# A change to a kernel

A Trainium2 kernel in raw Bass. Each change is traced through the code before it is run; then its result is given, and at the end why.

## The inputs

From the reference program:

~~~python
D_MODEL = 1024
BATCH = 1
SEQ = 256
DEPTH = 2
N_HEADS = 16
HEAD_DIM = 64
N_KV_HEADS = 4
ROT_DIM = HEAD_DIM // 4
ROPE_THETA = 500000.0
MOBA_BLOCK = 256
MOBA_TOPK = 3
MOBA_QCHUNK = 32
WINDOW = 128
D_FF = 2816
CONV_W = 3
N_A = DEPTH // 2
N_B = DEPTH - N_A
EPS = 1e-6
NEG = -1e30
DEPTH_2 = 1
N_MIXERS = 4
CHUNK = 64
CONV_K = 5
PLE_DIM = 256
GDN_QK_HEADS = 8
GDN_V_HEADS = 16
GDN_HEAD_DIM = 128
GDN_KEY_WIDTH = GDN_QK_HEADS * GDN_HEAD_DIM
GDN_VAL_WIDTH = GDN_V_HEADS * GDN_HEAD_DIM
GDN_CONV_CH = 2 * GDN_KEY_WIDTH + GDN_VAL_WIDTH
GDN_IN = GDN_CONV_CH + GDN_VAL_WIDTH + 4 * GDN_V_HEADS
M2_D_INNER = 2 * D_MODEL
M2_HEAD_DIM = 64
M2_HEADS = M2_D_INNER // M2_HEAD_DIM
M2_GROUPS = 4
M2_HEADS_PER_GROUP = M2_HEADS // M2_GROUPS
M2_STATE = 128
M2_CONV_CH = M2_D_INNER + 2 * M2_GROUPS * M2_STATE
M2_IN = M2_D_INNER + M2_CONV_CH + 2 * M2_HEADS
HG_EXPAND = 128
HG_HEADS = D_MODEL // HG_EXPAND
HG_WIDTH = HG_HEADS * HG_EXPAND
HG_IN = 5 * HG_WIDTH
GLA_HEADS = 4
def setup_inputs(seed=0):
    out = dict(first_inputs(seed))
    for name, value in second_inputs(seed + 1).items():
        if name != "x":
            out[name + "_2"] = value
    return out
def setup_inputs(seed=0):
    import zlib
    import numpy as np
    out = dict(_drawn_inputs(seed))
    spreads = {}
    factors = {'attn_norm': 8.0,
     'kv_norm': 7.343,
     'sinks_b': 33.605,
     'ffn_norm': 3.127,
     'conv_b': 5.176,
     'gdn_norm_w_2': 16.321,
     'moe_b_group_2': 64.0,
     'moe_b_router_2': 21.67}
    for name, (base, spread) in spreads.items():
        noise = np.random.default_rng([zlib.crc32(name.encode()), seed]).standard_normal(out[name].shape)
        drawn = base * np.exp(spread * noise) if base else spread * noise
        out[name] = jnp.asarray(drawn.astype(out[name].dtype))
    for name, factor in factors.items():
        out[name] = (out[name] * factor).astype(out[name].dtype)
    return out
~~~

## The kernel

This version passes the check below. Parts that the changes do not touch are left out, as marked.

~~~python
from contextlib import ExitStack
import numpy as np
import concourse.bass as bass
from concourse import mybir
F32 = mybir.dt.float32
BF16 = mybir.dt.bfloat16
I32 = mybir.dt.int32
ALU = mybir.AluOpType
ACT = mybir.ActivationFunctionType
AX = mybir.AxisListType
P = 128
T = 256
TT = T // P
D = 1024
KT = D // P
HD = 64
ROT = 16
FF = 2816
FT = FF // P
GH = 8
GV = 16
EXPERTS = 32
HID = 256
GROUPS = 4
SLOT = 8 * 1024
UNIT = 2 * 1024
EPS = 1e-6
LN_EPS = 1e-5
ALPHA = 2.0 ** 0.25
NEG = -1e30
LEVELS = (2, 4, 8, 16, 32, 64)
CAP = 64
PAIRS = EXPERTS // 2
TWO_PI = 6.283185307179586
MAGIC = 12582912.0
def level_mask(s):
    r = np.arange(P)
    same = (r[:, None] // (2 * s)) == (r[None, :] // (2 * s))
    return (same & ((r[:, None] // s) % 2 == 1) & ((r[None, :] // s) % 2 == 0)).astype(np.float32)
def constant_columns():
    r = np.arange(P)
    le = (r[:, None] <= r[None, :]).astype(np.float32)
    neg_above = np.where(r[None, :] > r[:, None], NEG, 0.0)
    neg_below = np.where(r[None, :] <= r[:, None], NEG, 0.0)
# ... lines 45 to 61 stand in the diff
        "place": np.broadcast_to(np.arange(CAP), (P, CAP)),
        "place_col": (r % CAP)[:, None],
    }
    return {k: np.ascontiguousarray(v, dtype=np.float32) for k, v in parts.items()}
def constant_slices():
    at, out = 0, {}
    for k, v in constant_columns().items():
        out[k] = (at, at + v.shape[1])
        at += v.shape[1]
    return out, at
class Chain:
    def __init__(self, eng, sem):
        self.eng, self.sem = eng, sem
        self.base, self.start, self.per, self.k = 0, 0, 0, 0
    def loop(self, per):
        self.base, self.per, self.k = self.start + self.k, per, per
    def iteration(self, i):
        assert self.k == self.per, (self.k, self.per)
        self.start, self.k = self.base + self.per * i, 0
    def end(self, n, fewer=0):
        assert self.k == self.per - fewer, (self.k, self.per)
        self.start, self.k = self.base + n * self.per - fewer, 0
    def __call__(self, ins):
        self.k += 1
        ins.then_inc(self.sem, 1)
        self.eng.wait_ge(self.sem, self.start + self.k)
def in_pairs(eng, n, body):
    m = 2 * ((n - 1) // 2)
    if m:
        with eng.Fori(0, m, 2) as i:
            body(i, 0, True)
            body(i + 1, 1, True)
    for j in range(m, n):
        body(j, j % 2, j < n - 1)
def build(nc, a, consts, comb_dram, out, last=9):
    ctx = ExitStack()
    with ctx:
        def sb(name, shape, dt=F32):
            return ctx.enter_context(nc.sbuf_tensor(name, shape, dt))
        def sem(name):
            return ctx.enter_context(nc.semaphore(name))
        where, n_const = constant_slices()
        cst = sb("cst", [P, n_const])
        def const(name):
            lo, hi = where[name]
            return cst[:, lo:hi]
        ident, ones = const("ident"), const("ones")
        class Arena:
# ... lines 110 to 113 left out
            def take(self, *shape):
                n = int(np.prod(shape))
                ap = self.mem[:, self.at:self.at + n]
                self.at += n
                assert self.at <= self.words, (self.at, self.words)
                names = "abcd"[:len(shape)]
                if len(shape) > 1:
                    ap = ap.rearrange(f"p ({' '.join(names)}) -> p {' '.join(names)}",
                                      **dict(zip(names[1:], shape[1:])))
                return ap
        W = sb("W", [P, 2, SLOT])
        xres = sb("xres", [P, TT, D])
# ... lines 126 to 135 left out
        pos_i = sb("pos_i", [P, TT], I32)
        pos_f = sb("pos_f", [P, TT])
        ang = sb("ang", [P, 4, TT, ROT // 2])
        cos16 = sb("cos16", [P, TT, ROT])
        sin16 = sb("sin16", [P, TT, ROT])
# ... lines 141 to 144 left out
        rows = work.take(7, P)[0:96]
        AW = 448
        st = work.take(2, TT, AW)
        rt = work.take(2, TT, 6, ROT)
        qT = work.take(2, T)
        kT = work.take(T)
# ... lines 151 to 155 left out
        PT = work.take(2, 384)
# ... lines 157 to 235 left out
        wb = ctx.enter_context(nc.psum_tensor("wb", [P, 4, 512], F32))
        all_acc = [acc[:, b, :] for b in range(4)]
        def bcast(ap, axis, n):
            x = ap.unsqueeze(axis)
            shape = list(x.shape)
            shape[axis] = n
            return x.to_broadcast(shape)
        s_const, s_x, s_rows, s_vec, s_pos = (sem(n) for n in ("const", "x_in", "rows_in", "vec_in", "pos_in"))
        s_zero = sem("zeros_set")
        dve_chain, act_chain, pool_chain = sem("dve_chain"), sem("act_chain"), sem("pool_chain")
# ... lines 246 to 275 left out
        for l, (n, pairs) in enumerate(((8, 1), (4, 2))):
# ... lines 277 to 280 left out
            att.append(Stage(f"att{l}", n, 3 + l, 1, counts, att[0] if l else None))
# ... lines 282 to 290 left out
            g.scored = sem("att_scored") if first else att[0].scored
# ... lines 292 to 301 left out
        for name, n in (("ffn0", FT // 2), ("ffn1", FT // 2), ("moe", EXPERTS)):
            counts = {"up": 2, "first": 4, "conv": 2, "silu": 2, "act": 2, "used": 1}
            ffn.append(Stage(name, n, 2, 2 if name == "moe" else 1, counts, ffn[-1] if ffn else None))
# ... lines 305 to 334 left out
                                      "output", "output_ready", "output_rms", "output_gated",
                                      "output_transposed", "OT_ready"))
        s_wout = [sem(f"w_out_loaded{s}") for s in range(2)]
        s_mixed = sem("gdn_output_projected")
        s_added, s_lnroot, s_lnvar = sem("ln_input_ready"), sem("ln_root"), sem("ln_var")
        s_small = sem("small_weights_in")
        rt_pe, rt_dve, rt_act = sem("router_tensor"), sem("router_vector"), sem("router_scalar")
        RT_LOGITS, RT_COUNTED, RT_TRANSPOSED = 1, 2, 3
        RT_GROUP_SHIFTED, RT_PAIR_DIFFERENCE, RT_COMB, RT_CHOSEN, RT_PLACES = 1, 2, 3, 4, 5
        RT_GROUP_EXP, RT_PAIR_EXP = 1, 2
        s_most, s_combT, s_comb_out = (sem(f"router_{n}") for n in ("most_ready", "combT_ready", "comb_stored"))
        s_moe_done = sem("experts_done")
        (r_sel, r_gath, r_xa, r_xd, r_up, r_silu, r_act, r_turned, r_aR, r_down, r_selout, r_ya, r_yd) = (
            sem(f"routed_{n}") for n in ("sel_in_ready", "gathered", "xg_ready_act", "xg_ready_dve", "up", "silu",
                                         "act", "act_transposed", "aR_ready", "down", "sel_out_ready",
                                         "y_ready_act", "y_ready_dve"))
        r_front = [sem(f"routed_front_loaded{s}") for s in range(2)]
        r_back = [sem(f"routed_back_loaded{s}") for s in range(2)]
        ple_pe, ple_act, s_wpe, s_prod = (sem(f"ple_{n}") for n in ("tensor", "scalar", "weights_in", "result"))
        def view(s, unit, shape):
            n = shape[0] * shape[1]
            return W[:, s, unit:unit + n].rearrange("p (a b) -> p a b", a=shape[0])
        def w_gate(s):
            return view(s, 0, (KT, 256))
        def w_up(s):
            return view(s, UNIT, (KT, 256))
        def w_down(s):
            return view(s, 2 * UNIT, (2, D))
        def w_both(s, x):
            return W[:, s, 2 * x * UNIT:(2 * x + 2) * UNIT].rearrange("p (h k c) -> p k h c", h=2, k=KT)
        def w_down_of(s):
            return wd_odd if s else wd_even
        def w_z(s):
            return view(s, 2 * UNIT, (KT, 256))
        def w_out(s):
            return view(s, 0, (8, D))
        def w_heads(l, s):
            return view(s, 0, (KT, 384 if l == 0 else 448))
        def w_o(l, s):
            return view(s, KT * 448, (l + 1, D))
        order = [att[0], ffn[0], att[1], ffn[1], ffn[2]]
# ... lines 376 to 381 stand in the diff
            def stage(k, g, fronts, fronts_before, per, load_front, load_back):
                for j in range(2):
                    if k:
                        prev = order[k - 1]
                        sp.wait_ge(prev.used, prev.before["used"] + prev.n - (prev.n - 1 - j) % 2)
                    load_front(j, j)
                    load_back(j, j)
                def later(i, s, _more):
                    sp.wait_ge(fronts, fronts_before + per * (i + 1))
                    load_front(i + 2, s)
                    sp.wait_ge(g.used, g.before["used"] + i + 1)
                    load_back(i + 2, s)
                in_pairs(sp, g.n - 2, later)
            def heads(l):
                g = att[l]
                w = a["w_qkv_a"][0] if l == 0 else a["w_q_b"][0]
                wo = a["w_o_a"][0] if l == 0 else a["w_o_b"][0]
                hw = 128 if l == 0 else 256
                def front(i, s):
                    dst = w_heads(l, s)
                    src = w.rearrange("(k p) c -> p k c", p=P)
                    if l == 0:
                        for part in range(3):
                            sp.dma_start(dst[:, :, part * P:(part + 1) * P],
                                         src[:, :, bass.ds(i * P + part * D, P)])\
                                .then_inc(g.front_in[s], 16)
                    else:
                        kv = a["w_kv_b"].rearrange("(k p) c -> p k c", p=P)
                        sp.dma_start(dst[:, :, 0:256], src[:, :, bass.ds(i * 256, 256)])\
                            .then_inc(g.front_in[s], 16)
                        for c in range(2):
                            sp.dma_start(dst[:, :, 256 + c * HD:256 + (c + 1) * HD],
                                         kv[:, :, bass.ds(i * HD, HD)]).then_inc(g.front_in[s], 16)
                        sp.dma_start(dst[:, :, 384:448], kv[:, :, bass.ds(i * HD + 256, HD)])\
                            .then_inc(g.front_in[s], 16)
                def back(i, s):
                    sp.dma_start(w_o(l, s), wo[bass.ds(i * hw, hw), :].rearrange("(f p) n -> p f n", p=P))\
                        .then_inc(g.back_in[s], 16)
                return front, back
            def feed(l):
# ... lines 422 to 441 left out
            if last >= 6:
                w_in = a["gdn_w_in_2"][0].rearrange("(k p) c -> p k c", p=P)
                def gfront(i, s):
                    for half, lo in ((0, 0), (1, D)):
                        sp.dma_start(w_gate(s)[:, :, half * P:(half + 1) * P], w_in[:, :, bass.ds(i * P + lo, P)])\
# ... lines 447 to 547 left out
            else:
# ... lines 549 to 552 left out
                sp.dma_start(out.rearrange("a (t p) n -> p (a t) n", p=P), xres[:]).then_inc(s_out, 16)
                sp.wait_ge(s_out, 16)
        @block.tensor
        def _(pe):
            pe.wait_ge(s_const, 16)
            pe.wait_ge(s_rows, ROW_LOADS * 16)
            for n, r in enumerate(ROW_TILES):
                ins = pe.transpose(wb[:, n // 4, (n % 4) * 128:(n % 4) * 128 + r], rows[0:r, n, :],
# ... lines 561 to 572 left out
            def clear_acc(c):
# ... lines 574 to 577 left out
                for b in range(4):
                    pe.matmul(all_acc[b], zeros[:, 0:P], zeros[:], start=True, stop=False, skip_group_check=True)
            def heads(l, c):
                g = att[l]
                kcol, vcol = g.pairs * P, g.pairs * P + P
                def proj(i, s, q):
                    t, half = q // 2, q % 2
                    if q == 0:
                        if not isinstance(i, int) or i > 0:
                            pe.wait_ge(g.copied, g.before["copied"] + i)
                        g.front_loaded(pe, i, s)
                    w = w_heads(l, s)
                    for k in range(4 * half, 4 * half + 4):
                        tok = slice(t * P, (t + 1) * P)
                        if l == 0:
                            ins = pe.matmul(wb[:, t, 0:384], hT[:, k, tok], w[:, k, :],
                                            start=k == 0, stop=k == KT - 1)
                        else:
                            ins = pe.matmul(wb[:, t, 0:256], hT[:, k, tok], w[:, k, 0:256],
                                            start=k == 0, stop=k == KT - 1)
                    if l == 1 and half == 1:
                        for k in range(KT):
                            ins = pe.matmul(wb[:, t, 256:448], hkT[:, k, tok], w[:, k, 256:448],
                                            start=k == 0, stop=k == KT - 1)
                    if q == 3:
                        ins.then_inc(g.proj, 1)
                def body(i, s, more):
                    chunks = list(range(4)) if more else []
                    def fill():
                        if chunks:
                            proj(i + 1, 1 - s, chunks.pop(0))
                    pe.wait_ge(g.roped, g.before["roped"] + i + 1)
                    for p in range(g.pairs):
                        for t in range(TT):
                            pe.transpose(wb[:, 2, (2 * p + t) * P:(2 * p + t + 1) * P],
                                         st[:, s, t, p * P:(p + 1) * P], ident)
                    for t in range(TT):
                        ins = pe.transpose(wb[:, 3, t * P:(t + 1) * P], st[:, s, t, kcol:kcol + P], ident)
                    ins.then_inc(g.heads_transposed, 1)
                    fill()
                    for p in range(g.pairs):
                        m = g.pairs * i + p
                        if p == 0:
                            pe.wait_ge(g.qT_ready, g.before["qT_ready"] + i + 1)
# ... lines 622 to 631 stand in the diff
                        for h in range(2):
                            pe.transpose(wb[:, 2 + h, 0:P], PR[:, h, 0:P], ident)
                            pe.transpose(wb[:, 2 + h, P:2 * P], PR[:, h, 129:257], ident)
                            ins = pe.transpose(wb[:, 2 + h, 2 * P:3 * P], PR[:, h, 257:385], ident)
                        ins.then_inc(g.probs_transposed, 1)
# ... lines 637 to 649 stand in the diff
                    pe.wait_ge(g.oT_ready, g.before["oT_ready"] + g.pairs * (i + 1))
                    g.back_loaded(pe, i, s)
                    for f in range(g.pairs):
                        for t in range(TT):
                            for n in range(2):
                                ins = pe.matmul(all_acc[2 * t + n], oT[:, f, t * P:(t + 1) * P],
                                                w_o(l, s)[:, f, n * 512:(n + 1) * 512],
                                                start=False, stop=False, skip_group_check=True)
                    ins.then_inc(g.used, 1)
                pe.wait_ge(s_hT, 4 * (c + 1) + (4 if l else 0))
                pe.wait_ge(s_hTa, 4 * (c + 1) + (4 if l else 0))
                for q in range(4):
                    proj(0, 0, q)
                clear_acc(c)
                in_pairs(pe, g.n, body)
            def feed(k, c):
                g = ffn[k]
                def up(i, s):
                    g.front_loaded(pe, i, s)
                    for f in range(2):
                        bank = 2 * s + f
                        for half, w in enumerate((w_gate(s), w_up(s))):
                            for kt in range(KT):
                                ins = pe.matmul(wb[:, bank, half * T:(half + 1) * T],
                                                w[:, kt, f * P:(f + 1) * P], hT[:, kt, :],
                                                start=kt == 0, stop=kt == KT - 1)
                        ins.then_inc(g.up, 1)
                def body(i, s, more):
                    if more:
                        up(i + 1, 1 - s)
                    g.back_loaded(pe, i, s)
                    for f in range(2):
                        pe.wait_ge(g.act, g.before["act"] + 2 * i + f + 1)
                        for t in range(TT):
                            for n in range(2):
                                ins = pe.matmul(all_acc[2 * t + n], aT[:, s, f, t * P:(t + 1) * P],
                                                w_down(s)[:, f, n * 512:(n + 1) * 512],
                                                start=False, stop=False, skip_group_check=True)
                    ins.then_inc(g.used if k < 2 or more else s_moe_done, 1)
                if k < 2:
# ... lines 690 to 697 left out
            def transpose_res(c, need):
                pe.wait_ge(s_xres, 2 * need)
                for b in range(4):
                    for j in range(2):
                        for t in range(TT):
                            ins = pe.transpose(wb[:, b, (2 * j + t) * P:(2 * j + t + 1) * P],
                                               xres[:, t, (2 * b + j) * P:(2 * b + j + 1) * P], ident)
# ... lines 705 to 708 left out
            def delta_rule():
# ... lines 710 to 714 left out
                pe.wait_ge(s_small, 16 * SMALL_LOADS)
# ... lines 716 to 721 left out
                for t in range(TT):
# ... lines 723 to 725 left out
                    ins = pe.matmul(acc[:, 1, 64 + t * 32:64 + (t + 1) * 32], ones,
# ... lines 727 to 749 left out
                def norms_and_sums(i):
                    pe.wait_ge(gd.sq, i + 1)
                    pe.matmul(wb[:, 3, :], ones, sq[:].rearrange("p a b -> p (a b)"), start=True, stop=True)\
                        .then_inc(gd.ss, 1)
                    pe.wait_ge(gd.silu, 4 * (i + 1))
                    for d in range(2):
                        pe.wait_ge(gd.gu, 2 * i + d + 1)
                        pe.matmul(wb[:, d, :], ones, gU[:, d].rearrange("p t v c -> p (t v c)"),
# ... lines 758 to 779 left out
                early = 3
                def body(i, s, more):
                    chunks = list(range(early, 12)) if more else []
# ... lines 783 to 855 left out
                    if more:
                        first_inverse(i + 1)
                        if further:
                            for q in range(early):
# ... lines 860 to 873 left out
                for q in range(early):
# ... lines 875 to 894 left out
            def route():
# ... lines 896 to 900 left out
                for t in range(TT):
                    for tile in range(t + 1):
                        pe.matmul(acc[:, 2, t * EXPERTS:(t + 1) * EXPERTS], const("le") if tile == t else ones,
                                  chosen[:, tile, :], start=tile == 0, stop=tile == t)
                for tile in range(TT):
                    ins = pe.matmul(acc[:, 2, TT * EXPERTS:(TT + 1) * EXPERTS], ones, chosen[:, tile, :],
# ... lines 907 to 914 left out
            def routed():
                def gather(j, half):
                    for k in range(4 * half, 4 * half + 4):
                        for t in range(TT):
                            ins = pe.matmul(wb[:, half, (k % 4) * P:(k % 4 + 1) * P],
                                            xres[:, t, k * P:(k + 1) * P],
# ... lines 921 to 923 left out
                def body(j, s, more):
# ... lines 925 to 954 left out
                    for h, ready in enumerate((r_ya, r_yd)):
                        pe.wait_ge(ready, j + 1)
                        for t in range(TT):
                            ins = pe.matmul(all_acc[2 * t + h], sel_out[:, t * P:(t + 1) * P],
                                            yR[:, h * 512:(h + 1) * 512],
                                            start=False, stop=False, skip_group_check=True)
# ... lines 961 to 969 left out
            if last >= 2:
                transpose_norm(1)
                feed(0, 1)
            if last >= 3:
                transpose_norm(2)
                heads(1, 2)
            if last >= 4:
                transpose_norm(3)
                feed(1, 3)
            if last >= 6:
                transpose_res(0, 5)
                delta_rule()
            if last >= 8:
                transpose_res(1, 6)
                experts()
                route()
                with pe.If(pe.value_load(most_i[0:1, 0:1]) < CAP + 1):
                    routed()
                with pe.Else():
                    feed(2, 6)
            if last >= 9:
                for k in range(2):
                    for t in range(TT):
                        ins = pe.transpose(wb[:, 0, (2 * k + t) * P:(2 * k + t + 1) * P],
                                           pt_in[:, t, k * P:(k + 1) * P], ident)
                ins.then_inc(ple_pe, 1)
                pe.wait_ge(ple_act, 1)
                transpose_res(2, 7)
                hT_plain(2)
                pe.wait_ge(s_wpe, 48)
                for t in range(TT):
                    for n in range(2):
                        for k in range(KT):
                            pe.matmul(all_acc[2 * t + n], hT[:, k, t * P:(t + 1) * P],
                                      W[:, 0, k * D + n * 512:k * D + (n + 1) * 512],
                                      start=k == 0, stop=k == KT - 1)
                        for k in range(2):
                            ins = pe.matmul(wb[:, 2 * t + n, :], pT[:, k, t * P:(t + 1) * P],
                                            view(1, 0, (2, D))[:, k, n * 512:(n + 1) * 512],
                                            start=k == 0, stop=k == 1)
# ... lines 1010 to 1015 stand in the diff
            act.activation(cos16[:, :, 0:8], ang[:, 0], ACT.Sin, scale=0.5).then_inc(s_sin, 1)
            def squares(c, normalise=True):
                act.wait_ge(s_xres, 2 * c) if c else act.wait_ge(s_x, 16)
                if c:
                    act.wait_ge(s_trn, 4 * c)
                for t in range(TT):
                    act.activation(xn[:, t, :], xres[:, t, :], ACT.Square, accum_out=ss[:, t:t + 1])\
                        .then_inc(s_sum, 1)
                act.wait_ge(s_ms, c + 1)
                act.activation(rstd[:], ss[:], ACT.Sqrt).then_inc(s_root, 1)
                if not normalise:
                    return
                act.wait_ge(s_rstd, c + 1)
                act.activation(xn[:, 1, :], xres[:, 1, :], ACT.Copy, scale=rstd[:, 1:2]).then_inc(s_xn, 1)
            def evac_norm(c, gains):
                act.wait_ge(s_cols, 1)
                for b in (1, 3):
                    act.wait_ge(s_trn, 4 * c + b + 1)
                    for k in (2 * b, 2 * b + 1):
                        for dst, base in gains:
                            act.activation(dst[:, k, :], wb[:, b, k % 2 * T:(k % 2 + 1) * T], ACT.Copy,
                                           scale=cols[:, 0, base + k:base + k + 1]).then_inc(s_hTa, 1)
            def heads(l):
                g = att[l]
                width = 384 if l == 0 else 448
                def body(i, s, more):
                    act.wait_ge(g.proj, g.before["proj"] + i + 1)
                    act.activation(st[:, s, :, 0:width], wb[:, 0:2, 0:width], ACT.Copy).then_inc(g.copied, 1)
                    act.wait_ge(g.heads_transposed, g.before["heads_transposed"] + i + 1)
                    act.activation(qT[:, 0:g.pairs, :], wb[:, 2, 0:g.pairs * T].rearrange("p (a b) -> p a b", b=T),
                                   ACT.Copy, scale=HD ** -0.5).then_inc(g.qT_ready, 1)
                    for p in range(g.pairs):
                        m = g.pairs * i + p
                        act.wait_ge(g.max_ready, g.before["max_ready"] + 2 * (m + 1))
                        w0 = 128 + l
                        for h in range(2):
                            for q, (lo, hi) in enumerate(((0, w0), (129, 385 + l))):
                                act.activation(PR[:, h, lo:hi], SM[:, h, lo:hi], ACT.Exp, bias=nm[:, q, h:h + 1],
                                               accum_out=rs[:, h, q:q + 1]).then_inc(g.exped, 1)
                        act.wait_ge(g.probs_transposed, g.before["probs_transposed"] + m + 1)
                        act.activation(PT[:, 0, :], wb[:, 2, 0:384], ACT.Copy).then_inc(g.pt_ready_act, 1)
# ... lines 1057 to 1059 left out
            def feed(l):
                g = ffn[l]
                w2, bias = cols[:, 2 + 2 * l, 0:2 * FT], cols[:, 2 + 2 * l, 2 * FT:4 * FT]
                def body(i, s, more):
                    for f in range(2):
                        act.wait_ge(g.up, g.before["up"] + 2 * i + f + 1)
                        for half in range(2):
                            col = 2 * i + f + half * FT
# ... lines 1068 to 1080 left out
            def delta_rule():
# ... lines 1082 to 1084 left out
                act.wait_ge(s_small, 16 * SMALL_LOADS)
                act.activation(alog[:], alog[:], ACT.Exp).then_inc(gd.gates_exp, 1)
                act.wait_ge(gd.gates_exp, 3)
                act.activation(gate_in[:, 5], gate_in[:, 3], ACT.Ln, bias=ones[:, 0:1]).then_inc(gd.gates_exp, 1)
# ... lines 1089 to 1127 left out
                def norms(i):
                    act.wait_ge(gd.ss, i + 1)
                    link(act.activation(lnq[:], wb[:, 3, :].rearrange("p (a b) -> p a b", a=2), ACT.Ln, scale=0.25,
                                        bias=const("eps")))
# ... lines 1132 to 1152 left out
                def body(i, s, more):
# ... lines 1154 to 1174 left out
                    link(act.activation(osl[:], oss[:], ACT.Ln, scale=1.0 / P, bias=const("eps")))
# ... lines 1176 to 1263 left out
        def _(dve):
            link = Chain(dve, dve_chain)
            dve.memset(zeros[:], 0.0).then_inc(s_zero, 1)
            dve.wait_ge(s_const, 16)
            dve.wait_ge(s_pos, 16)
            link(dve.tensor_copy(pos_f[:], pos_i[:]))
            link(dve.tensor_tensor(ang[:, 0], bcast(pos_f[:], 2, 8), bcast(const("freq"), 1, TT), ALU.mult))
# ... lines 1271 to 1285 left out
            def rms(c):
                dve.wait_ge(s_sum, 2 * (c + 1))
                dve.tensor_scalar(ss[:], ss[:], 1.0 / D, EPS, ALU.mult, ALU.add).then_inc(s_ms, 1)
# ... lines 1289 to 1291 left out
                dve.tensor_scalar(xn[:, 0, :], xres[:, 0, :], rstd[:, 0:1], None, ALU.mult).then_inc(s_xn, 1)
# ... lines 1293 to 1300 left out
            def add_acc(c, g):
                dve.wait_ge(g.used, g.before["used"] + g.n)
                for t in range(TT):
                    dve.tensor_tensor(xres[:, t, :].rearrange("p (n c) -> p n c", n=2), acc[:, 2 * t:2 * t + 2, :],
                                      xres[:, t, :].rearrange("p (n c) -> p n c", n=2), ALU.add)\
                        .then_inc(s_xres, 1)
            def heads(l):
# ... lines 1308 to 1311 left out
                def body(i, s, more):
                    link.iteration(i)
                    dve.wait_ge(g.copied, g.before["copied"] + i + 1)
                    sv = st[:, s, :, 0:nh * HD].rearrange("p t (h e) -> p t h e", e=HD)
                    c16, s16 = bcast(cos16[:], 2, nh), bcast(sin16[:], 2, nh)
                    link(dve.tensor_tensor(rt[:, 0, :, 0:nh, :], sv[:, :, :, 0:ROT], c16, ALU.mult))
                    link(dve.tensor_tensor(rt[:, 1, :, 0:nh, 0:8], sv[:, :, :, 8:16], s16[:, :, :, 0:8], ALU.mult))
                    link(dve.tensor_tensor(rt[:, 1, :, 0:nh, 8:16], sv[:, :, :, 0:8], s16[:, :, :, 8:16], ALU.mult))
                    dve.tensor_tensor(sv[:, :, :, 0:ROT], rt[:, 0, :, 0:nh, :], rt[:, 1, :, 0:nh, :], ALU.add)\
                        .then_inc(g.roped, 1)
                    dve.wait_ge(g.heads_transposed, g.before["heads_transposed"] + i + 1)
                    dve.tensor_copy(kT[:], wb[:, 3, 0:T]).then_inc(g.kT_ready, 1)
                    for p in range(g.pairs):
# ... lines 1325 to 1332 left out
                        for q, (lo, hi) in enumerate(((0, 128 + l), (129, 385 + l))):
                            dve.tensor_reduce(nm[:, q, :], SM[:, :, lo:hi], AX.X, ALU.max, negate=True)\
# ... lines 1335 to 1337 left out
                        for h in range(2):
                            for q, (lo, hi) in enumerate(((0, 128), (129, 385))):
                                dve.tensor_scalar(PR[:, h, lo:hi], PR[:, h, lo:hi], rr[:, h, q:q + 1], None,
                                                  ALU.mult).then_inc(g.normed, 1)
                        dve.wait_ge(g.probs_transposed, g.before["probs_transposed"] + m + 1)
                        dve.tensor_copy(PT[:, 1, :], wb[:, 3, 0:384]).then_inc(g.pt_ready_dve, 1)
# ... lines 1344 to 1346 left out
            def feed(l):
                g = ffn[l]
                taps = [cols[:, 1 + 2 * l, j * 2 * FT:(j + 1) * 2 * FT] for j in range(2)]
                def body(i, s, more):
                    link.iteration(i)
                    for f in range(2):
                        dve.wait_ge(g.first, g.before["first"] + 4 * i + 2 * f + 2)
                        for half in range(2):
                            col = 2 * i + f + half * FT
# ... lines 1356 to 1373 left out
            def final_norm():
                dve.wait_ge(s_sum, 2 * 5)
                dve.tensor_scalar(ss[:], ss[:], 1.0 / D, EPS, ALU.mult, ALU.add).then_inc(s_ms, 1)
                dve.wait_ge(s_root, 5)
                link(dve.reciprocal(rstd[:], rstd[:]))
                for t in range(TT):
                    dve.scalar_tensor_tensor(xres[:, t, :], xres[:, t, :], rstd[:, t:t + 1], gain[:], ALU.mult,
# ... lines 1381 to 1386 left out
            def pairs_at(ap, i, lo, hi, step):
                x = ap[:].rearrange("p t d h -> p (t d) h")[:, lo:hi:step, bass.ds(2 * i, 2)]
                return bcast(x, 3, P)
            def delta_rule():
                dve.wait_ge(gd.gates_in, 1)
                dve.wait_ge(s_small, 16 * SMALL_LOADS)
# ... lines 1393 to 1412 left out
                def taps(i, tile):
                    u = wb[:, tile // 2, tile % 2 * T:(tile % 2 + 1) * T]
                    c = cq[:, tile, :]
                    for n, (j, dst, src) in enumerate(((0, slice(2, T), slice(0, T - 2)),
                                                       (1, slice(1, T), slice(0, T - 1)),
                                                       (3, slice(0, T - 1), slice(1, T)),
                                                       (4, slice(0, T - 2), slice(2, T)))):
                        row = 5 if j < 3 else 6
                        ins = dve.scalar_tensor_tensor(c[:, dst], u[:, src],
# ... lines 1422 to 1533 left out
            def layernorm(c, done, count, inc):
                dve.wait_ge(done, count)
                for t in range(TT):
                    x2 = xres[:, t, :].rearrange("p (n c) -> p n c", n=2)
# ... lines 1538 to 1541 left out
                for t in range(TT):
                    dve.wait_ge(s_added, 2 * c + t + 1)
                    for n in range(2):
                        link(dve.bn_stats(bst[:, t, n, :], xres[:, t, n * 512:(n + 1) * 512]))
# ... lines 1546 to 1553 left out
                for t in range(TT):
                    link(dve.tensor_scalar(xres[:, t, :], xres[:, t, :], mv[:, t, 0:1], lrs[:, t:t + 1],
                                           ALU.subtract, ALU.mult))
                    link(dve.tensor_tensor(xres[:, t, :], xres[:, t, :], gain[:], ALU.mult))
                    dve.tensor_tensor(xres[:, t, :], xres[:, t, :], offset[:], ALU.add).then_inc(s_xres, 1)
# ... lines 1559 to 1635 left out
                    link.loop(2)
                    in_pairs(dve, g.n, body)
                    link.end(g.n)
            rms(0)
            evac_norm(0, [(hT, 0)])
            heads(0)
            add_acc(0, att[0])
            if last >= 2:
                rms(1)
                evac_norm(1, [(hT, 24)])
                feed(0)
                add_acc(1, ffn[0])
            if last >= 3:
                dve.wait_ge(s_vec, VEC_LOADS * 16)
                rms(2)
                evac_norm(2, [(hT, 8), (hkT, 16)])
                heads(1)
                add_acc(2, att[1])
            if last >= 4:
                rms(3)
                evac_norm(3, [(hT, 32)])
                feed(1)
                add_acc(3, ffn[1])
            if last >= 5:
                final_norm()
            if last >= 6:
                evac_plain(0)
                delta_rule()
                layernorm(0, s_mixed, 2, 12)
            if last >= 8:
                evac_plain(1)
                route()
                experts()
                layernorm(1, s_moe_done, 1, 14)
            if last >= 9:
                evac_plain(2)
                for t in range(TT):
                    dve.wait_ge(ple_act, t + 2)
                    x2 = xn[:, t, :].rearrange("p (n c) -> p n c", n=2)
                    link(dve.tensor_tensor(x2, x2, wb[:, 2 * t:2 * t + 2, :], ALU.mult))
# ... lines 1676 to 1697 stand in the diff
                pool.dma_start(dst, src.to_broadcast([P, src.shape[1]])).then_inc(s_vec, 16)
            small = [(dtb[:], a["gdn_dt_bias_2"].rearrange("a z h -> a (z h)").to_broadcast([P, 2 * GV])),
                     (alog[:], a["gdn_a_log_2"].rearrange("a z h -> a (z h)").to_broadcast([P, 2 * GV])),
                     (nwh[:], a["gdn_norm_w_2"].to_broadcast([P, P])),
                     (wab[:], a["gdn_w_in_2"][0].rearrange("(k p) c -> p k c", p=P)[:, :, 6 * D:6 * D + 64]),
                     (wr[:, :, 0:4], a["moe_w_group_2"][0].rearrange("(k p) c -> p k c", p=P)),
                     (wr[:, :, 4:36], a["moe_w_router_2"][0].rearrange("(k p) c -> p k c", p=P)),
# ... lines 1705 to 1710 stand in the diff
            if last < 6:
                return
            pool.wait_ge(gd.gates_ready, 1)
            def heads_of(ap, i, d):
                return bcast(ap[:, :, d, bass.ds(2 * i, 2)], 3, P)
            def wide(ap):
                return bcast(bcast(ap, 1, 2), 1, TT)
            def sums(i):
                for d, m in ((0, const("le")), (1, const("ge"))):
                    if not isinstance(i, int) or i > 0:
                        pool.wait_ge(gd.row, 2 * i)
                        pool.wait_ge(gd.expo, 2 * i)
                    pool.tensor_tensor(gU[:, d], wide(m), heads_of(gG, i, d), ALU.mult).then_inc(gd.gu, 1)
                    pool.tensor_tensor(LG[:, d], wide(const("lim")[:, d * P:(d + 1) * P]), heads_of(gC, i, d),
                                       ALU.subtract).then_inc(gd.lgr, 1)
            def decays(i):
                for d in range(2):
                    pool.wait_ge(gd.decay, 2 * i + d + 1)
                    pool.tensor_tensor(DB[:, d], DM[:, d], heads_of(gB, i, d), ALU.mult).then_inc(gd.db, 1)
            def quarters(i):
                for d in range(2):
                    pool.wait_ge(gd.am, 2 * i + d + 1)
                    pool.tensor_tensor(GI[:, d].rearrange("p t v c -> p (t v) c"),
                                       AM[:, d].rearrange("p t v c -> p (t v) c"),
                                       bcast(const("first")[:, d * P:(d + 1) * P], 1, 4), ALU.mult)\
                        .then_inc(gd.n1, 1)
            def first_inverse(i):
                pool.wait_ge(gd.n1, 2 * i + 2)
                for d in range(2):
                    pool.tensor_tensor(YI[:, d].rearrange("p t v c -> p (t v) c"),
                                       GI[:, d].rearrange("p t v c -> p (t v) c"),
                                       bcast(ident, 1, 4), ALU.add).then_inc(gd.y2, 1)
            def body(i, s, more):
                pool.wait_ge(gd.zsilu, i + 1)
                pool.tensor_tensor(zn[:].rearrange("p t (v c) -> p (t v) c", v=2),
                                   zs[:].rearrange("p t (v c) -> p (t v) c", v=2),
                                   bcast(nwh[:], 1, 4), ALU.mult).then_inc(gd.zready, 1)
                if more:
                    sums(i + 1)
                    decays(i + 1)
                    quarters(i + 1)
                    pool.wait_ge(gd.r2, i + 1)
                    first_inverse(i + 1)
                pool.wait_ge(gd.on, i + 1)
            sums(0)
            decays(0)
            quarters(0)
            first_inverse(0)
            in_pairs(pool, GH, body)
# ... lines 1760 to 1766 stand in the diff
def split_two_pi():
    a = 6.28125
    b = round((TWO_PI - a) * 2 ** 19) / 2 ** 19
    return a, b, TWO_PI - a - b
TWO_PI_PARTS = split_two_pi()
_UNUSED = ("m2_", "hg_", "gla_")
def kernel(**inputs):
    import numpy as _np
    import concourse.bacc as _bacc
    from concourse import mybir as _mybir
    from concourse.bass_utils import run_bass_kernel_spmd as _run
    nc = _bacc.Bacc("TRN2", target_bir_lowering=False, num_devices=1)
    arrays, args = {}, {}
    for name, value in inputs.items():
        if name.startswith(_UNUSED):
            continue
        v = _np.ascontiguousarray(value)
        arrays[f"in_{name}_dram"] = v
        args[name] = nc.dram_tensor(f"in_{name}_dram", v.shape, _mybir.dt.from_np(v.dtype), kind="ExternalInput").ap()
    table = _np.concatenate(list(constant_columns().values()), axis=1)
    arrays["constants"] = table
    consts = nc.dram_tensor("constants", table.shape, _mybir.dt.float32, kind="ExternalInput").ap()
    comb = nc.dram_tensor("comb_scratch", [EXPERTS, 2, T], _mybir.dt.float32, kind="Internal").ap()
    out = nc.dram_tensor("out_dram", [1, T, D], _mybir.dt.float32, kind="ExternalOutput").ap()
    build(nc, args, consts, comb, out, LAST)
    r = _run(nc, [arrays], core_ids=[0])
    return r.results[0]["out_dram"]
LAST = 9
~~~

## The check

Each version is built for the chip and then run in the instruction-level simulator with its race detector on. The run must end, and the outputs must be finite and agree with the reference within bounds. A version can fail by a data race, a semaphore race, a deadlock, NaN or inf, wrong values, a read of memory that it has not written, or a refusal by the build. The simulator fills memory that was never written with NaN and refuses most reads of bytes that still belong to an earlier tile.

## Change 1, to the kernel above

~~~diff
--- before.py
+++ after.py
@@ -45,17 +45,17 @@
     zero = np.zeros((P, P))
     parts = {
         "ident": np.eye(P),
+        "mask0": np.concatenate([neg_above, zero, neg_above], 1),
+        "mask1": np.concatenate([neg_above, neg_below, neg_above], 1),
+        "freq": np.broadcast_to(500000.0 ** (-np.arange(0, ROT, 2, dtype=np.float32) / ROT), (P, ROT // 2)),
+        "eps": np.full((P, 1), EPS),
         "ones": np.ones((P, P)),
         "le": le,
         "ge": le.T,
-        "mask0": np.concatenate([neg_above, zero, neg_above], 1),
-        "mask1": np.concatenate([neg_above, neg_below, neg_above], 1),
         "lim": np.concatenate([np.where(le > 0, 0.0, NEG), np.where(le.T > 0, 0.0, NEG)], 1),
         "first": np.concatenate([-level_mask(1).T, -level_mask(1)], 1),
         "levels": np.concatenate([m for s in LEVELS for m in (level_mask(s), level_mask(s).T)], 1),
-        "freq": np.broadcast_to(500000.0 ** (-np.arange(0, ROT, 2, dtype=np.float32) / ROT), (P, ROT // 2)),
         "rank": np.broadcast_to(np.arange(8, 0, -1), (P, 8)),
-        "eps": np.full((P, 1), EPS),
         "qscale": np.full((P, 1), np.log(0.5 * P ** -0.5)),
         "kscale": np.full((P, 1), np.log(0.5)),
         "lneps": np.full((P, 1), LN_EPS),
@@ -376,6 +376,11 @@
         block = ctx.enter_context(nc.Block())
         @block.sync
         def _(sp):
+            with nc.allow_non_contiguous_dma(reason="256 positions"):
+                sp.dma_start(pos_i[:], a["positions"].rearrange("a (t p) -> p (a t)", p=P)).then_inc(s_pos, 16)
+            early = where["ones"][0]
+            sp.dma_start(cst[:, 0:early], consts[:, 0:early]).then_inc(s_const, 16)
+            sp.dma_start(xres[:], a["x"].rearrange("a (t p) n -> p (a t) n", p=P)).then_inc(s_x, 16)
             sp.sem_inc(att[0].used, 1)
             sp.sem_inc(ffn[0].used, 1)
             sp.sem_inc(gd.OT, 1)
@@ -622,10 +627,11 @@
                             pe.wait_ge(g.kT_ready, g.before["kT_ready"] + i + 1)
                         else:
                             pe.wait_ge(g.oT_ready, g.before["oT_ready"] + m)
-                        for h in range(2):
-                            rw = slice(h * HD, (h + 1) * HD)
-                            pe.matmul(wb[:, 2 + h, 0:P], qT[rw, p, 0:P], kT[rw, 0:P], start=True, stop=True)
-                            ins = pe.matmul(wb[:, 2 + h, P:3 * P], qT[rw, p, P:T], kT[rw, :], start=True, stop=True)
+                        for lo, hi in ((0, P), (P, 3 * P)):
+                            for h in range(2):
+                                rw = slice(h * HD, (h + 1) * HD)
+                                ins = pe.matmul(wb[:, 2 + h, lo:hi], qT[rw, p, lo:lo + P], kT[rw, 0:hi - lo],
+                                                start=True, stop=True)
                         ins.then_inc(g.scored, 1)
                         fill()
                         pe.wait_ge(g.normed, g.before["normed"] + 4 * (m + 1))
@@ -637,13 +643,13 @@
                         fill()
                         pe.wait_ge(g.pt_ready_act, g.before["pt_ready_act"] + m + 1)
                         pe.wait_ge(g.pt_ready_dve, g.before["pt_ready_dve"] + m + 1)
-                        for h in range(2):
-                            v = slice(vcol + h * HD, vcol + (h + 1) * HD) if l == 0 else slice(vcol, vcol + HD)
-                            rw = slice(h * HD, (h + 1) * HD)
-                            pe.matmul(wb[rw, 2, 0:T], st[:, s, 0, v], PT[:, h, 0:T], start=True, stop=False,
-                                      skip_group_check=True)
-                            ins = pe.matmul(wb[rw, 2, P:T], st[:, s, 1, v], PT[:, h, T:T + P], start=False,
-                                            stop=True, skip_group_check=True)
+                        for t in range(TT):
+                            for h in range(2):
+                                v = slice(vcol + h * HD, vcol + (h + 1) * HD) if l == 0 else slice(vcol, vcol + HD)
+                                rw = slice(h * HD, (h + 1) * HD)
+                                ins = pe.matmul(wb[rw, 2, t * P:T], st[:, s, t, v],
+                                                PT[:, h, 0:T] if t == 0 else PT[:, h, T:T + P],
+                                                start=t == 0, stop=t == 1, skip_group_check=True)
                         ins.then_inc(g.pv, 1)
                     while chunks:
                         fill()
@@ -1010,6 +1016,18 @@
                     ins.then_inc(ple_pe, 1)
         @block.scalar
         def _(act):
+            loads = [(0, 0, a["attn_norm"].rearrange("l (k p) -> (l k) p", p=P)),
+                     (0, 16, a["kv_norm"].rearrange("(k p) -> k p", p=P)),
+                     (0, 24, a["ffn_norm"].rearrange("l (k p) -> (l k) p", p=P))]
+            for l in range(2):
+                cw = a["conv_w"][l].rearrange("j (k p) -> (j k) p", p=P)
+                loads += [(1 + 2 * l, 0, cw[0:4 * FT]), (2 + 2 * l, 0, cw[4 * FT:6 * FT]),
+                          (2 + 2 * l, 2 * FT, a["conv_b"][l].rearrange("(k p) -> k p", p=P))]
+            gw = a["gdn_conv_w_2"][0].rearrange("j (k p) -> (j k) p", p=P)
+            loads += [(5, 0, gw[0:96]), (6, 0, gw[96:160])]
+            assert len(loads) == ROW_LOADS
+            for n, r, src in loads:
+                act.dma_start(rows[r:r + src.shape[0], n, :], src).then_inc(s_rows, 16)
             link = Chain(act, act_chain)
             act.wait_ge(s_ang, 1)
             act.activation(sin16[:, :, 8:16], ang[:, 0], ACT.Sin).then_inc(s_sin, 1)
@@ -1676,22 +1694,6 @@
                     dve.tensor_tensor(xn[:, t, :], xn[:, t, :], xres[:, t, :], ALU.add).then_inc(s_prod, 1)
         @block.gpsimd
         def _(pool):
-            pool.dma_start(xres[:], a["x"].rearrange("a (t p) n -> p (a t) n", p=P)).then_inc(s_x, 16)
-            pool.dma_start(cst[:], consts).then_inc(s_const, 16)
-            with nc.allow_non_contiguous_dma(reason="256 positions"):
-                pool.dma_start(pos_i[:], a["positions"].rearrange("a (t p) -> p (a t)", p=P)).then_inc(s_pos, 16)
-            loads = [(0, 0, a["attn_norm"].rearrange("l (k p) -> (l k) p", p=P)),
-                     (0, 16, a["kv_norm"].rearrange("(k p) -> k p", p=P)),
-                     (0, 24, a["ffn_norm"].rearrange("l (k p) -> (l k) p", p=P))]
-            for l in range(2):
-                cw = a["conv_w"][l].rearrange("j (k p) -> (j k) p", p=P)
-                loads += [(1 + 2 * l, 0, cw[0:4 * FT]), (2 + 2 * l, 0, cw[4 * FT:6 * FT]),
-                          (2 + 2 * l, 2 * FT, a["conv_b"][l].rearrange("(k p) -> k p", p=P))]
-            gw = a["gdn_conv_w_2"][0].rearrange("j (k p) -> (j k) p", p=P)
-            loads += [(5, 0, gw[0:96]), (6, 0, gw[96:160])]
-            assert len(loads) == ROW_LOADS
-            for n, r, src in loads:
-                pool.dma_start(rows[r:r + src.shape[0], n, :], src).then_inc(s_rows, 16)
             vec = [(sink[:], a["sinks_b"]), (gain[:], a["final_norm"].rearrange("(a n) -> a n", a=1))]
             assert len(vec) == VEC_LOADS
             for dst, src in vec:
@@ -1705,6 +1707,8 @@
                      (br[:, 0:4], a["moe_b_group_2"].to_broadcast([P, 4])),
                      (br[:, 4:36], a["moe_b_router_2"].to_broadcast([P, 32])),
                      (pt_in[:], a["p_2"][0].rearrange("b (t p) c -> p (b t) c", p=P))]
+            late = where["ones"][0]
+            small.append((cst[:, late:], consts[:, late:]))
             assert len(small) == SMALL_LOADS
             for dst, src in small:
                 pool.dma_start(dst, src).then_inc(s_small, 16)
@@ -1760,7 +1764,7 @@
 ROW_TILES = (40, 88, 88, 88, 88, 96, 64)
 ROW_LOADS = 11
 VEC_LOADS = 2
-SMALL_LOADS = 9
+SMALL_LOADS = 10
 def tap_col(j, tile, i):
     j = j if j < 3 else j - 3
     return 32 * j + (i if tile == 0 else i + GH if tile == 1 else 2 * i + 2 * GH + tile - 2)
~~~

### Trace

1. Hunks, in order.
 - Constants: `mask0`, `mask1`, `freq`, `eps` move ahead of `ones`, so the columns of `cst` shift.
 - Sync: now loads `pos_i` (s_pos), `cst[:, 0:early]` (s_const) and `xres` (s_x).
 - Tensor scores: loop order over `h` and column range swapped; banks 2 and 3 of `wb`.
 - Tensor PV: loop order over `t` and `h` swapped; bank 2, partition halves `rw`.
 - Scalar: the eleven `rows` loads (s_rows) are issued here.
 - Gpsimd: those loads and the x, constants and position loads are removed.
 - Gpsimd: `small` gains `cst[:, late:]`, on s_small.
 - `SMALL_LOADS` goes from 9 to 10.

2. Do the columns agree with the table? `constant_slices()` iterates `constant_columns()`, and `kernel` concatenates the values of the same dict. Both follow the new order. The widths before `ones` are 128 + 384 + 384 + 8 + 1 = 905, so `early` = `late` = 905. The two loads write 0:905 and 905:n_const, which neither overlap nor leave a hole. Readers go by name through `const(...)`, so no fixed column index goes stale in the printed lines.

3. Are the counts right?
 - s_const gets one load of 16, and its readers wait for 16.
 - s_x and s_pos get 16 each, as waited (`act.wait_ge(s_x, 16)`, `dve.wait_ge(s_pos, 16)`).
 - s_rows: 3 + 2·3 + 2 = 11 loads, total 176 = `ROW_LOADS * 16`.
 - s_small: dtb, alog, nwh, wab, wr twice, br twice and pt_in make 9; the constants make 10. The total is 160, and every printed wait is `16 * SMALL_LOADS` = 160.
 
 Waiting for the total of all the increments admits no partial completion, so several DMAs in flight on one semaphore do no harm.

4. Can SP and ACT carry the moved loads? The Trainium skill's DMA page ties casts and accumulates to GpSimd. `cst` and `consts` are both float32. `pos_i` is int32 and `xres` and `rows` are F32. The printed input code does not state the dtype of `positions` or `x`. The passing code loads weights such as `w_qkv_a` from SP into the F32 `W`, which supports float32 parameters; an int32 `positions` is plausible but unprinted. This leaves a small residue. The element-wise position load is still inside `allow_non_contiguous_dma`, with 256 runs, far below 65,535 per engine. The rows loads have a contiguous last dim of 128 elements. The destination `rows[r:r + n, n, :]` takes its partitions from dim 0. Tile 0 fills rows 0–39 (16 + 8 + 16), matching `ROW_TILES[0]` = 40; the conv tiles fill 88, or 44 + 44; the last two fill 96 and 64. None is read beyond what is written.

5. Who reads the early constants? DVE reads `freq` after `dve.wait_ge(s_const, 16)`. PE reads `ident` after `pe.wait_ge(s_const, 16)`. The masks belong to attention on engines past that wait. ACT reads `eps` in `delta_rule`, and ACT first passed `act.wait_ge(s_ang, 1)`, whose increment comes from DVE work built on `ang`. That DVE work follows the s_const wait, so the order is carried.

6. Who reads the late constants, and could one read come before s_small?
 - PE's `ones` reads at `acc[:, 1, 64 + t * 32:...]` come after `pe.wait_ge(s_small, 16 * SMALL_LOADS)`. Those in `norms_and_sums` and `route` are later on the same queue.
 - ACT's `bias=ones[:, 0:1]` comes after ACT's own s_small wait.
 - DVE waits on it at the head of `delta_rule`; `rank` and `place` would belong to routing, later.
 - Pool reads `le`, `ge`, `lim` in `sums(0)` with no s_small wait of its own. It does have `pool.wait_ge(gd.gates_ready, 1)`. The increment is in left-out lines. The gates need `alog` and `dtb`, which are themselves s_small loads, and both ACT and DVE wait for all 160 before touching them. So the late columns have landed before `gates_ready` can rise.
 - Attention and feed show no use of `ones`, `le` or the others in the printed lines. DVE lines 1271–1285, 1325–1332 and similar gaps cannot be checked.

7. Does the late write meet a concurrent reader? DVE and PE may read columns below 905 during the load, which writes only 905 and up. No byte is shared.

8. Does anything depend on the removed Pool loads being issued first? `xres` is first read by ACT after s_x. DVE's `xres[:, 0, :]` read follows `s_sum`, which ACT raises after that wait. The first later write of `xres` is in `add_acc`, far downstream of ACT. `rows` is read by PE after `s_rows` = 176. On SP, the DMAs precede `sp.sem_inc(att[0].used, 1)` without waiting on anything, so nothing can lock. ACT's DMAs come before its first wait too.

9. Scores, `p` = 0. The new order is h0 cols 0:128 (bank 2), h1 cols 0:128 (bank 3), h0 cols 128:384 (bank 2), h1 cols 128:384 (bank 3). For lo = 0 the shapes are qT 0:128 with kT 0:128. For lo = 128, qT is 128:256, kT 0:256, output 256 wide. These are the old operands. Can row tiles collide? h0 uses rows 0–63, h1 rows 64–127, and they can run concurrently. The skill's PSUM page forbids different row tiles in one bank at once; here h0 owns bank 2 and h1 owns bank 3. The second `start=True` in a bank clears bits and not data, and no group there accumulates afterwards, so cols 0:128 survive. `ins` is the last-issued matmul, and matmuls complete in program order per the tensor engine page, so one increment per pair on `g.scored` covers all four. The neighbouring `fill()` writes banks 0 and 1 with full rows. The middle pairs and the last repeat this with only `m` changing.

10. PV. The new sequence is:
 - t0 h0: `wb[0:64, 2, 0:256]`, start.
 - t0 h1: `wb[64:128, 2, 0:256]`, start.
 - t1 h0: `wb[0:64, 2, 128:256]`, accumulate.
 - t1 h1: `wb[64:128, 2, 128:256]`, accumulate.

 Now two groups are open in one bank. Does h1's start wipe h0's written bits before h0's t1 adds? The zero region is the bank times the quadrants written: h0 has quadrants 0 and 1, h1 has 2 and 3. The PSUM page calls groups in different quadrants independent, and says the back end's simulator uses the quadrant rule. So h0's bits for 128:256 remain set and t1 adds. Operands: t=0 uses `st[:, s, 0, v]` with `PT[:, h, 0:T]`, t=1 uses `st[:, s, 1, v]` with `PT[:, h, T:T + P]`, the same as before. For l=1 `v` is shared by both heads, as before.

11. Can the PV matmuls collide physically? All four contract over 128 rows, so there is a single row tile. h0 and h1 are column tiles at 0 and 64, which may access one bank on disjoint partitions. Old bank 2 contents were read by ACT before `pt_ready_act`, and bank 3 by DVE before `pt_ready_dve`; both waits precede the loop. `ins` is t1 h1, again the last issued, so `g.pv` counts one per pair as before.

12. Weighing. Every printed reader of a moved load still has a direct or inherited wait, the totals match, and the matmul reorderings keep operands and last instruction. The riskiest new access is the interleaved accumulation in bank 2, closed by `rw` placing each head in its own two quadrants. Next is Pool's read of the late constants, closed by `pool.wait_ge(gd.gates_ready, 1)` resting on the s_small waits. What remains is an unseen early reader of a late constant, or an unexpected input dtype on a hardware queue. The forecast is that the version will pass.

Verdict before the run: it passes the check (chance of passing: 89 in 100).

### Result

The version passed the check.

## Why change 1 passed

A near version failed with a data race:

~~~text
RaceCondition: Single-core race (core 0)
READ(cst) without proper synchronization with prior op WRITE(cst) that updates small_weights_in to 160, but this READ only waited on small_weights_in >= 0. The prior op is SDMA packets on SWDGE queue 0 (qPoolDynamic) engines 0,1,2,3,4,5,6,7,8,9,10,11,12,13,14,15 (#11 on engine 0).
Prior Instruction I-7179 :  PL DMACopy out=[dt.float32@cst_set+521:[[3413, 128], [1, 2892]]] in=[dt.float32@constants_set+521:[[3413, 128], [1, 2892]]] queue=qPoolDynamic mode=Copy oob_is_err=True cce_op=AluOpType.bypass single_packet=False ant_dge_precooked=False  update:S[small_weights_in]+=16
[cut]
~~~

From that version to this one:

~~~diff
--- before.py
+++ after.py
@@ -47,7 +47,7 @@
         "ident": np.eye(P),
         "mask0": np.concatenate([neg_above, zero, neg_above], 1),
+        "mask1": np.concatenate([neg_above, neg_below, neg_above], 1),
         "freq": np.broadcast_to(500000.0 ** (-np.arange(0, ROT, 2, dtype=np.float32) / ROT), (P, ROT // 2)),
         "eps": np.full((P, 1), EPS),
-        "mask1": np.concatenate([neg_above, neg_below, neg_above], 1),
         "ones": np.ones((P, P)),
         "le": le,
@@ -379,5 +379,5 @@
             with nc.allow_non_contiguous_dma(reason="256 positions"):
                 sp.dma_start(pos_i[:], a["positions"].rearrange("a (t p) -> p (a t)", p=P)).then_inc(s_pos, 16)
-            early = where["mask1"][0]
+            early = where["ones"][0]
             sp.dma_start(cst[:, 0:early], consts[:, 0:early]).then_inc(s_const, 16)
             sp.dma_start(xres[:], a["x"].rearrange("a (t p) n -> p (a t) n", p=P)).then_inc(s_x, 16)
@@ -1708,5 +1708,5 @@
                      (br[:, 4:36], a["moe_b_router_2"].to_broadcast([P, 32])),
                      (pt_in[:], a["p_2"][0].rearrange("b (t p) c -> p (b t) c", p=P))]
-            late = where["mask1"][0]
+            late = where["ones"][0]
             small.append((cst[:, late:], consts[:, late:]))
             assert len(small) == SMALL_LOADS
~~~

The easiest place to break is the split of `cst`: columns from `late` on arrive on `s_small`, and no printed attention code waits for it. The order of the dict keeps this right. `mask1` stands before `ones`, so `early = where["ones"][0]` is 128 + 384 + 384 + 8 + 1 = 905, and both masks, `freq` and `eps` come with `s_const`.

In the near version `mask1` followed `eps`, and both splits were `where["mask1"][0]` = 128 + 384 + 8 + 1 = 521. The message shows exactly that late write: start 521, width 2892 of 3413, raising `small_weights_in` to 160, against a read that waited only for 0. It does not name the reader. Likely it is DVE's `mask1` read in `heads(1)`, in left-out lines: DVE has waited for `s_const` and `s_vec` there, while its `s_small` wait comes first in `delta_rule`. Before the change one load on `s_const` covered the whole table.

The deciding rule is from the DMA page: data has landed only at the full completion count, so here a reader of the late columns needs that wait itself or by inheritance. The remaining late columns have it: PE, ACT and DVE wait for `16 * SMALL_LOADS` = 160 in `delta_rule`, and Pool waits for `gd.gates_ready`.

On a chip. No chip run of this version is shown, and a pass in the simulator leaves that open.

The trace in hindsight. The forecast was right. Steps 5 and 6 decided it: masks in the early part, late constants behind `s_small`. Step 5 put this in one clause, "The masks belong to attention on engines past that wait", without naming the layer 1 mask as the riskiest read.

Step 9 is false in "repeat this with only `m` changing": in layer 1 `g.pairs` is 2, so `qT[rw, p, ...]` also goes from p = 0 to 1, and p = 1 waits on `g.oT_ready` instead of `g.qT_ready` and `g.kT_ready`.

Step 5's mask reads, and step 6's `gates_ready` increment and its `rank` and `place` readers, rested on left-out lines. The pass settles, for the simulator, step 4's dtype doubt, step 6's unseen early reader and step 10's interleaved groups in bank 2.

To carry over. When one constant load is split over two semaphores, list every named slice behind the split and find, for each reader, a wait for the full count of the semaphore that now covers it, its own or inherited.
